# A change to a kernel

A Trainium2 kernel in raw Bass. Each change is traced through the code before it is run; then its result is given, and at the end why.

## The inputs

From the reference program:

~~~python
D_MODEL = 1024
BATCH = 1
SEQ = 512
DEPTH = 2
N_MIXERS = 2
HEAD_DIM_A = 64
DIL_GROUPS = ((128, 1), (512, 4), (2048, 16))
HEADS_PER_GROUP_A = 6
N_HEADS_A = HEADS_PER_GROUP_A * len(DIL_GROUPS)
WIDTH_A = N_HEADS_A * HEAD_DIM_A
N_BUCKETS = 32
T5_MAX_DISTANCE = 1024
N_HEADS_B = 16
QK_NOPE_DIM = 64
QK_ROPE_DIM = 32
V_HEAD_DIM = 64
Q_LORA_RANK = 256
KV_LORA_RANK = 128
WIDTH_B = N_HEADS_B * V_HEAD_DIM
IN_B = Q_LORA_RANK + KV_LORA_RANK + QK_ROPE_DIM + WIDTH_B
ROPE_THETA = 10000.0
Q_BLOCK = 128
DEPTH_A = (DEPTH + N_MIXERS - 1) // N_MIXERS
DEPTH_B = DEPTH // N_MIXERS
DEEPNORM_ALPHA = (2.0 * DEPTH) ** 0.25
DEEPNORM_BETA = (8.0 * DEPTH) ** -0.25
LN_EPS = 1e-5
RMS_EPS = 1e-6
NEG_INF = -1e30
N_META = 16
D_RNN = D_MODEL
LRU_HEADS = 16
LRU_HEAD_DIM = D_RNN // LRU_HEADS
CONV_A = 4
LRU_C = 8.0
D_CONV = D_MODEL
CONV_B = 3
N_GROUPS = 4
EXPERTS_PER_GROUP = 8
N_EXPERTS = N_GROUPS * EXPERTS_PER_GROUP
TOP_K = 2
D_EXPERT = D_MODEL // 2
BLK = 128
def setup_inputs(seed=0):
    out = dict(first_inputs(seed))
    for name, value in second_inputs(seed + 1).items():
        if name != "x":
            out[name + "_2"] = value
    return out
def setup_inputs(seed=0):
    import zlib
    import numpy as np
    out = dict(_drawn_inputs(seed))
    spreads = {}
    factors = {'c': 2.848,
     'rel_bias': 8.0,
     'ada_b': 8.0,
     'a_w_in': 4.845,
     'a_w_out': 6.33,
     'b_w_in': 2.958,
     'b_q_norm': 8.0,
     'b_w_uq': 8.0,
     'b_kv_norm': 8.0,
     'b_w_out': 2.967,
     'lru_conv_b_2': 3.353,
     'lru_b_a_2': 41.419,
     'lru_b_i_2': 21.352,
     'moe_b_group_2': 5.532,
     'moe_b_expert_2': 17.858}
    for name, (base, spread) in spreads.items():
        noise = np.random.default_rng([zlib.crc32(name.encode()), seed]).standard_normal(out[name].shape)
        drawn = base * np.exp(spread * noise) if base else spread * noise
        out[name] = __import__('jax').numpy.asarray(drawn.astype(out[name].dtype))
    for name, factor in factors.items():
        out[name] = (out[name] * factor).astype(out[name].dtype)
    return out
~~~

## The kernel

This version passes the check below. Parts that the changes do not touch are left out, as marked.

~~~python
from collections import deque
from contextlib import ExitStack
import numpy as np
import concourse.bass as bass
from concourse import mybir
F32 = mybir.dt.float32
BF16 = mybir.dt.bfloat16
I32 = mybir.dt.int32
U32 = mybir.dt.uint32
ALU = mybir.AluOpType
ACT = mybir.ActivationFunctionType
AX = mybir.AxisListType
# ... lines 13 to 20 left out
HPG = 6
HD = 64
WA = GROUPS * HPG * HD
GW = HPG * HD
GC = GW // P
NB = 32
# ... lines 27 to 55 left out
def bucket(rel):
    half, exact = NB // 2, NB // 4
# ... lines 58 to 61 left out
def constants():
    d = 255 - np.arange(2 * 256)
    sel = np.zeros((NB + 1, GROUPS, 512), np.float32)
    for g, dil in enumerate(DILS):
# ... lines 66 to 70 left out
        for i in range(512):
            sel[bucket(rel[i]) if ok[i] else NB, g, i] = 1.0
    heads = np.zeros((HPG, GC, P), np.float32)
# ... lines 74 to 78 left out
    cos, sin = np.cos(ang).T, np.sin(ang).T
    rot = np.stack([np.concatenate([cos, cos]), np.concatenate([-sin, sin])], axis=1).astype(np.float32)
    return {"bucket_sel": sel, "head_sel": heads, "rotary": np.tile(rot, (4, 1, 1))}
FIRST_MODS = (0, 2, 1, 3)
LATE_MODS = [(0, 4), (0, 5)] + [(1, s) for s in range(6)]
MOD_AT = (3, 7, 11, 15, 27, 28, 29, 30)
def expert_stream(l):
    out = [("expert", l, (e, w)) for e in range(FIXED) for w in range(2)] + [("expert", l, (e, 2)) for e in range(FIXED)]
    for e in range(FIXED, NE):
        out += [("expert", l, (e, w)) for w in range(2)] + [("expert", l, (e - 1, 2))] * (e > FIXED)
    return out + [("expert", l, (NE - 1, 2))]
def plan_slabs():
    out = [("ada", 0, s) for s in FIRST_MODS]
    for g in range(GROUPS):
        out += [("win_a", 0, (t, g)) for t in range(3)]
        if g == 1:
            out += [("ada", l, s) for l, s in LATE_MODS[:4]]
        if g == 2:
            out += [("ada", l, s) for l, s in LATE_MODS[4:]]
    out += [("win_a", 0, (3, g)) for g in range(GROUPS)]
    out += [("wout_a", 0, s) for s in range(3)]
    out += [("win_b", 0, s) for s in range(3)] + [("ukv", 0, 0), ("uq", 0, 0)]
    out += [("wout_b", 0, s) for s in range(2)]
    out += [("lru_in", 0, s) for s in (0, 2, 1, 3)] + [("lru_out", 0, s) for s in range(2)]
    out += expert_stream(0)
    out += [("sc_in", 0, (t, h)) for h in range(2) for t in (1, 2, 0)] + [("sc_out", 0, s) for s in range(2)]
    out += expert_stream(1)
    return out
STREAM = plan_slabs()
TURN = {k: n for n, k in enumerate(STREAM)}
def place_slabs():
    slot, use, prev, last, ring_at = [], [], [], {}, 0
    for n, (kind, l, at_) in enumerate(STREAM):
        if kind == "expert":
            if n == TURN[("expert", l, (0, 0))]:
                cycle = deque([(ring_at + j) % RING for j in range(RING)] + list(range(RING, SLABS)))
            if cycle[0] == LENT and l == 0 and at_[0] > LAST_LENT:
                cycle.popleft()
            s = cycle[0]
            cycle.rotate(-1)
        else:
            s, ring_at = ring_at, (ring_at + 1) % RING
        slot.append(s)
        prev.append(last.get(s))
        use.append(1 if prev[-1] is None else use[prev[-1]] + 1)
        last[s] = n
    return slot, use, prev
SLOT, USE, PREV = place_slabs()
PROWS = {}
_at = 0
for _n, _k in (("c", 8), ("ada_b", 48), ("qn", 2), ("kvn", 1), ("conv_w", 32), ("conv_b", 8), ("b_a", 8),
               ("b_i", 8), ("lam", 8)):
    PROWS[_n] = _at
    _at += _k
NROWS = _at
SC0 = P
LN0 = SC0 + 24
LNROWS = 80
HEAVY_AT = tuple(range(FIXED, FIXED + 4 * HEAVY, 4))
def expert_ranks():
    light = iter(range(HEAVY, NE - FIXED))
    return [NE - FIXED + s if s < FIXED else HEAVY_AT.index(s) if s in HEAVY_AT else next(light) for s in range(NE)]
RANK = expert_ranks()
def expert_blocks():
    return [(s, RANK[s] + min(RANK[s], HEAVY) + i) for s in range(NE) for i in range(1 + (RANK[s] < HEAVY))]
BLOCKS = expert_blocks()
assert [c for _, c in BLOCKS] == [NBS - FIXED + i for i in range(FIXED)] + [c for g in range(HEAVY) for c in (
    2 * g, 2 * g + 1, *range(2 * HEAVY + 3 * g, 2 * HEAVY + 3 * g + 3))] + list(range(5 * HEAVY, NBS - FIXED))
LENT_BACK = sum(s <= LAST_LENT for s, _ in BLOCKS)
BLOCKS_TO = [sum(s <= t for s, _ in BLOCKS) for t in range(NE)]
assert len(BLOCKS) == NBS and sorted(c for _, c in BLOCKS) == list(range(NBS))
def routers_after(order, hold):
    after = [[order[i - 1]] if i else [] for i in range(len(order))]
    if hold:
        after[1:4] = [], [order[0]], [order[1], order[2]]
    return after
def with_router(out, l, order, hold=False):
    j = []
    for t, done_ in zip(order, routers_after(order, hold)):
        j += [f"{out}_{t}"] + [f"router{l}_{s}" for s in done_]
# ... lines 159 to 166 stand in the diff
    j += [f"fac_{c}" for c in range(9)]
    j += [f"outA_{t}" for t in range(NT)]
    j += [f"lat_{c}" for c in range(3)] + ["kr4", "rms0", "rms1", "lat_3"] + ["gateb1", "sgB_0", "sgB_1"] + [f"vB_{t}" for t in range(NT)]
    j += ["qr_0", "kn_0", "qn_0", "kn_2", "qn_2"]
    j += [f"sgB_{c}" for c in range(2, DC)]
    for h in range(4, HB, 2):
        j += [f"qr_{h}"] * (h % 4 == 0) + [f"kn_{h}", f"qn_{h}"]
    j += [f"outB_{t}" for t in range(NT)]
    for c in range(DC):
        j += [f"uy_{c}", f"ux_{c}"] * (c < WHOLE_LRU) + ([f"ra_{c - 1}", f"ri_{c - 1}"] if c else [])
    j += ["ra_7", "ri_7"]
    j += ["metaC"] + with_router("outC", 0, ORDER_C, hold=True)
    j += ["cg_0", "cv_0"]
    j += with_router("outD", 1, (0, 1, 2, 3))
    return j
# ... lines 182 to 188 stand in the diff
for _i in range(7):
    FILL_A.setdefault(32 + _i * 4 // 7, []).append(f"sgA_{_i}")
for _g in range(2):
    FILL_A[33 + _g] += [f"negmax{_g}", f"den{_g}"]
SEVEN = 7
WHOLE_LRU = 2
LRU_PAIRS = DC - WHOLE_LRU
LRU_DONE, LRU_READ = SEVEN * LRU_PAIRS, 6 * LRU_PAIRS
SC_PAIRS = [p for c in range(DC) for p in [("conv", c)] * (c > 0) + [("gate", c - 1)] * (c % 2)]
SC_PAIR = {p: i for i, p in enumerate(SC_PAIRS)}
JOBS = plan_jobs()
JOB = {n: i for i, n in enumerate(JOBS)}
assert len(JOB) == len(JOBS)
OUT = {n: i for i, n in enumerate(n for n in JOBS if n[:3] == "out")}
UNITS_A = [(0, 2 * c + i, n) for c in range(GC) for n in range(NT) for i in range(2)] + \
    [(g, h, None) for g in (1, 2) for h in range(HPG)]
NUA = len(UNITS_A)
NUB = HB * NT
def unit_b(u):
    return 2 * (u // 8) + u % 2, u % 8 // 2
def pair_ahead(u, at):
    return 2 * (u // 8 + 1) if u >= 8 and u // 8 < HB // 2 - 1 and u % 8 == at else None
def build(nc, a, out):
    with ExitStack() as ctx:
        def sb(name, shape, dt=F32):
            return ctx.enter_context(nc.sbuf_tensor(name, shape, dt))
        def sem(name):
            return ctx.enter_context(nc.semaphore(name))
        ring = sb("ring", [P, RING * SLAB])
        arena = sb("arena", [P, 25600])
        lnp = sb("lnp", [P, 2, D])
        gate_b = arena[:, 5120:6144]
        ident = sb("ident", [P, P])
        ones = sb("ones", [P, P])
        before = sb("before", [P, P], BF16)
        ones_h = sb("ones_h", [P, P], BF16)
        cols = sb("cols", [P, LN0 + LNROWS])
        csilu = sb("csilu", [P, 2, DC])
        fold1 = csilu
        mod = sb("mod", [P, 2, 24])
        lamc = sb("lamc", [P, 4, DC])
        half_b = sb("half_b", [P, 2, DC])
        spec = sb("spec", [P, 64])
        eps_col = spec[:, 63:64]
        expert_of = arena[:, 25552:25584]
        group_of = sb("group_of", [P, NE])
        negm = sb("negm", [P, GROUPS, NT, HPG])
        den = arena[:, 25472:25472 + GROUPS * NT * HPG].rearrange("p (g t h) -> p g t h", g=GROUPS, t=NT)
        nmax = sb("nmax", [P, 8])
        dsum = sb("dsum", [P, 8])
        slot_tok = arena[:, 24784:24784 + NBLK].bitcast(I32)
        half_id = arena[:, 24848:24848 + NBLK].bitcast(I32)
        pair_tok = arena[:, 24904:24904 + NPR].bitcast(I32)
        row_cols = arena[:, 24924:24924 + 4 * DC].rearrange("p (l i c) -> p l i c", l=2, i=2)
        key_bias = sb("key_bias", [P, NE])
        upper = sb("upper", [P, 1])
        empty_row = negm[0:1].rearrange("p g t h -> p (g t h)")[:, 0:NBLK]
        order_i = mod[0:NE].rearrange("p l n -> p (l n)")[:, 0:1].bitcast(I32)
        over_i = sb("over_i", [1, NOVER + 1], I32)
        gates = arena[:, 25584:25594].rearrange("p (k t) -> p k t", k=2)
        ps = ctx.enter_context(nc.psum_tensor("ps", [P, 8, 512], F32))
        def at(o, n):
            return arena[:, o:o + n]
        X = at(0, 5 * D).rearrange("p (t d) -> p t d", d=D)
        HT = at(6144, DC * TM).rearrange("p (c t) -> p c t", t=TM)
        R0 = 10368
        M0 = R0 + 1920
        qkv_at = [0, R0 + 4608]
        oT_a = at(R0, 9 * S).rearrange("p (c t) -> p c t", t=S)
        bias0 = at(R0 + 9216, HPG * 384).rearrange("p (h j) -> p h j", j=384)
        bias12 = [at(R0 + 11520 + 768 * g, HPG * P).rearrange("p (h j) -> p h j", j=P) for g in range(2)]
        scores_sb = [at(R0 + 13056 + 512 * i, 512) for i in range(3)]
        pt_a = [at(4608, 512), at(R0 + 14592, 512), lnp[:, 1, 0:512], lnp[:, 1, 512:D]]
        x_first = at(qkv_at[1], NT * D).rearrange("p (t d) -> p t d", d=D)
        q_g = [at(qkv_at[g % 2], GC * S).rearrange("p (c t) -> p c t", t=S) for g in range(GROUPS)]
        k_g = [at(qkv_at[g % 2] + 1536, GC * S).rearrange("p (c t) -> p c t", t=S) for g in range(GROUPS)]
        v_g = [at(qkv_at[g % 2] + 3072, NT * GW).rearrange("p (t f) -> p t f", f=GW) for g in range(GROUPS)]
        sg_a = at(qkv_at[1], 9 * S).rearrange("p (c t) -> p c t", t=S)
        rows_m = at(R0 + 9216, 3 * S).rearrange("p (g t) -> p g t", t=S)
        rows_d = at(R0 + 10752, 3 * S).rearrange("p (g t) -> p g t", t=S)
# ... lines 269 to 353 left out
        bsel = at(R0 + 1792, 1536).rearrange("p (g i) -> p g i", g=3)
        relb = at(R0 + 3328, 18)
        hsel = lnp[0:HPG, 0, 0:GC * P].rearrange("p (c f) -> p c f", f=P)
# ... lines 357 to 362 left out
        bvec = dram("bias_vectors", [HPG, 3, 512])
# ... lines 364 to 439 left out
        def taken(eng, name):
            eng.wait_ge(proj_free[JOB[name] % 2], JOB[name] // 2 + 1)
# ... lines 442 to 485 left out
        def consumed(turn):
# ... lines 487 to 494 left out
            last = {
                "ada": lambda: f"mod{l}_{s}",
                "win_a": lambda: f"qkv{s[1]}_{(2, 5, 9)[s[0]]}" if s[0] < 3 else f"sgA_{3 * s[1] + 2}",
# ... lines 498 to 646 left out
        def _(pe):
            count = [0]
            def begin(name, ahead=0):
                n = count[0] + ahead
                assert JOBS[n] == name, (JOBS[n], name)
                if n >= 2:
                    pe.wait_ge(proj_free[n % 2], n // 2)
                return ps[:, 2 * (n % 2), :], ps[:, 2 * (n % 2) + 1, :]
            def end(ins):
                ins.then_inc(proj_done, 1)
                count[0] += 1
            def product(dst, pairs):
                for i, (w, m) in enumerate(pairs):
                    ins = pe.matmul(dst, w, m, start=i == 0, stop=i == len(pairs) - 1)
                return ins
# ... lines 662 to 689 left out
                        for s in after[i]:
                            router(s)
                    if hold and i == 2:
                        turn_tile(k, order[1])
                if early:
                    start_early(early, k)
                turn_tile(k, order[-1])
                if router:
                    router(order[-1])
            def router(l):
                def tile(t):
                    n = TURNED[((3, 5)[l], t)]
                    for h in range(2):
                        pe.wait_ge(turn_copied[h], n + 1)
                    pe.wait_ge(rw_in, 16 * 8)
                    b0, _ = begin(f"router{l}_{t}")
                    end(product(b0[0:rows_of(t), 0:36], [(HT[:, k, tokens(t)], rw[:, l, k, :]) for k in range(DC)]))
                return tile
            started = {}
            SPLIT = META + 3 * P
            def chunk(banks, w, cols_, moving, m, lo, hi):
                for b, (s0, s1) in [(banks[0], moving)] if isinstance(moving[0], int) else zip(banks, moving):
                    c0, c1 = max(s0, lo), min(s1, hi)
                    if c0 < c1:
                        ins = product(b[0:m, c0 - s0:c1 - s0], [(w[:, k, cols_], HT[:, k, c0:c1]) for k in range(DC)])
                return ins
            def start_early(jobs, k, t=2, lo=0, hi=SPLIT):
                for h in range(2):
                    pe.wait_ge(turn_copied[h], TURNED[(k, t)] + 1)
                for i, (name, turn, w, cols_, moving) in enumerate(jobs):
                    if lo == 0:
                        landed(pe, turn)
                        started[name] = begin(name, i)
                    chunk(started[name], w, cols_, moving, P, lo, hi)
            def feature_major(name, w, cols_, moving, m=P):
                lo = SPLIT if name in started else 0
                banks = started.pop(name) if name in started else begin(name)
                end(chunk(banks, w, cols_, moving, m, lo, TM))
            WHOLE = (META, TM)
            BOTH = ((0, TM // 2), (TM // 2, TM))
            def out_products(b, h, tile, y, parts, ks):
                r = rows_of(tile)
                for k in ks:
                    w, kk = parts[k]
                    ins = pe.matmul(b[0:r, :], y(k), w[:, kk, 512 * h:512 * h + 512], start=k == 0, stop=k == len(parts) - 1)
                return ins
            def start_out(name, ahead, tile, y, parts, made=None):
                started[name] = begin(name, ahead)
                for k in range(len(parts) - 1):
                    if made:
                        pe.wait_ge(made, k + 1)
                    for h, b in enumerate(started[name]):
                        out_products(b, h, tile, y, parts, (k,))
            def token_major(name, tile, y, parts, middle=None):
                n = len(parts)
                ks = range(n - 1 if name in started else 0, n)
                b0, b1 = started.pop(name) if name in started else begin(name)
                out_products(b0, 0, tile, y, parts, ks).then_inc(half_out, 1)
                if middle:
                    out_products(b1, 1, tile, y, parts, ks[:4])
                    middle()
                    ks = ks[4:]
                end(out_products(b1, 1, tile, y, parts, ks))
            def modulation(l, s):
                acc = slab(TURN[("ada", l, s)])[:, 0:512]
                pe.wait_ge(mod_sum, 6 * l + s + 1)
                b0, _ = begin(f"mod{l}_{s}")
                for m in range(4):
                    ins = pe.matmul(b0[:, m:m + 1], acc[:, P * m:P * (m + 1)], ones[:, 0:1], start=True, stop=True)
                end(ins)
            def gate_rows(l):
                pe.wait_ge(diag_ready, l + 1)
                b0, b1 = begin(f"gateb{l}")
                product(b0, [(ones[:], gate_b[:, 0:512])])
                end(product(b1, [(ones[:], gate_b[:, 512:1024])]))
            pe.wait_ge(pool_set, 3)
            pe.wait_ge(prow_in, 16 * 9)
            b0, _ = begin("params")
            end(pe.transpose(b0[:, 0:NROWS], prow[0:NROWS, :], ident[0:NROWS, 0:NROWS]))
            def tables():
# ... lines 770 to 780 stand in the diff
                if i == 0:
                    pe.wait_ge(csilu_ready, 1)
                landed(pe, turn)
                b0, b1 = begin(name, ahead)
                for k in range(DC):
                    h = k % 2
                    ins = pe.matmul(b0[64 * h:64 * h + 64, :], csilu[:, 1, k:k + 1].to_broadcast([P, 64]), w[:, k, :],
                                    start=k < 2, stop=k >= DC - 2)
                ins.then_inc(mod_row, 1)
                return b1
            def mod_columns(i, b1):
                pe.wait_ge(mod_sum, i + 1)
                for m in range(4):
                    ins = pe.matmul(b1[:, 2 * m:2 * m + 2], mod_rows[i][:, P * m:P * (m + 1)], ident[:, 0:P:64], start=True, stop=True)
                end(ins)
            into = mod_product(0, 0)
            for i in range(1, 4):
                then = mod_product(i, 1)
                mod_columns(i - 1, into)
                into = then
            for t, h in FIRST_TURNS[:2]:
                first_turn(t, h)
            mod_columns(3, into)
            for t, h in FIRST_TURNS[2:]:
                first_turn(t, h)
            def first_queries():
                turn = TURN[("win_a", 0, (0, 0))]
                landed(pe, turn)
                w = shaped(turn, DC, GW)
                banks = [begin("qkv0_0")[0], begin("qkv0_1", 1)[0]]
                for half in range(2):
                    pe.wait_ge(first_act, 2 * half + 2)
                    pe.wait_ge(first_vec, 2 * half + 2)
                    for c in range(2):
                        for k in range(4 * half, 4 * half + 4):
                            ins = pe.matmul(banks[c], w[:, k, P * c:P * (c + 1)], HT[:, k, META:TM], start=k == 0, stop=k == DC - 1)
                        if half:
                            end(ins)
            def qkv(g, i):
                t = 0 if i < 3 else 1 if i < 6 else 2
                turn = TURN[("win_a", 0, (t, g))]
                landed(pe, turn)
                w = shaped(turn, DC, GW)
                if t < 2:
                    c = i - 3 * t
                    feature_major(f"qkv{g}_{i}", w, slice(P * c, P * (c + 1)), WHOLE)
                else:
                    n = i - 6
                    b0, _ = begin(f"qkv{g}_{i}")
                    lhs = [(HT[:, k, META + P * n:META + P * (n + 1)] if g == 0 else
                            HT[:, k, META + n:TM:4]) for k in range(DC)]
                    end(product(b0[:, 0:GW], [(lhs[k], w[:, k, :]) for k in range(DC)]))
            def sg_a_job(c):
                turn = TURN[("win_a", 0, (3, c // 3))]
                landed(pe, turn)
                feature_major(f"sgA_{c}", shaped(turn, DC, GW), slice(P * (c % 3), P * (c % 3 + 1)), WHOLE)
            def rows_job(name):
                g = int(name[-1])
                pe.wait_ge(probs_ready, (24, 30, 36)[g])
                b0, _ = begin(name)
                for n in range(NT):
                    ins = pe.transpose(b0[0:HPG, P * n:P * (n + 1)], (negm if name[0] == "n" else den)[:, g, n, :], ident[:])
                end(ins)
# ... lines 844 to 851 stand in the diff
                for n in (n,) if g == 0 else range(NT):
                    t = slice(P * n, P * (n + 1))
                    k0, k1 = (max(0, n - 1), min(NT, n + 2)) if g == 0 else (n, n + 1)
                    o = 0 if g == 0 else P * n
                    for i in range(2):
                        q, k = (x[g][64 * i:64 * i + 64, c, :] for x in (q_g, k_g))
                        ins = pe.matmul(ps[:, 4 + i, o:o + P * (k1 - k0)], q[:, t], k[:, P * k0:P * k1], start=True, stop=True)
                        if g == 0 or n == NT - 1:
                            ins.then_inc(scores_ready, 1)
            def width_a(u):
                g, _, n = UNITS_A[u]
                return 512 if g else P * (min(NT, n + 2) - max(0, n - 1))
            def turn_probs(u, sp, width):
                pe.wait_ge(probs_ready, u + 1)
                if u >= 2:
                    pe.wait_ge(pt_copied, u - 1)
                b = ps[:, (6, 1)[u % 2], :]
                for i in range(width // P):
                    ins = pe.transpose(b[:, P * i:P * (i + 1)], sp[u % 3][:, P * i:P * (i + 1)], ident[:])
# ... lines 871 to 876 stand in the diff
                    pe.wait_ge(o_copied, pair - 1)
                o = ps[:, (7, 3)[pair % 2], :]
                if g == 0:
                    k0, k1 = max(0, n - 1), min(NT, n + 2)
                    terms = [(P * n, k, P * (k - k0), k == k0, k == k1 - 1) for k in range(k0, k1)]
                else:
                    terms = [(P * k, k, P * k, True, True) for k in range(NT)]
                for q, k, p, first, last in terms:
                    for i in range(2):
                        ins = pe.matmul(o[64 * i:64 * i + 64, q:q + P], v_g[g][:, k, HD * (h + i):HD * (h + i + 1)],
                                        pt_a[(u + i) % 4][:, p:p + P], start=first, stop=last)
                        if k == terms[-1][1]:
                            ins.then_inc(pv_done, 1)
            first_queries()
# ... lines 891 to 896 stand in the diff
                for name in FILL_A.get(u, []):
                    if name[:3] == "qkv":
                        qkv(int(name[3]), int(name[5:]))
                    elif name[:3] == "mod":
                        modulation(int(name[3]), int(name[5:]))
                    elif name == "gateb0":
                        gate_rows(0)
                    elif name[:-1] in ("negmax", "den"):
                        rows_job(name)
                    else:
                        sg_a_job(int(name[4:]))
                if 1 <= u <= NUA:
                    turn_probs(u - 1, scores_sb, width_a(u - 1))
                if u >= 3 and u % 2:
                    pv_a(u - 3)
            rows_job("negmax2")
            rows_job("den2")
            sg_a_job(7)
            sg_a_job(8)
            pe.wait_ge(factors_ready, 1)
            for c in range(9):
                b0, _ = begin(f"fac_{c}")
                end(product(b0, [(hsel[:, c % 3, :], rows_m[0:HPG, c // 3, :])]))
            turns = [TURN[("wout_a", 0, s)] for s in range(3)]
            for t in turns:
                landed(pe, t)
            parts = [(shaped(turns[k // 4], 4 if k < 8 else 1, D), k % 4) for k in range(9)]
            taken(pe, "fac_7")
            taken(pe, "fac_8")
            pe.wait_ge(pt_copied, NUA)
            pe.wait_ge(o_copied, 9)
            t0 = TURN[("win_b", 0, 0)]
            w = shaped(t0, DC, 416)
            out_and_turn(1, range(NT), lambda t, middle: token_major(f"outA_{t}", t, lambda k: oT_a[:, k, P * t:P * (t + 1)], parts, middle),
                         early=[(f"lat_{c}", t0, w, slice(P * c, P * (c + 1)), WHOLE) for c in range(2)])
            ht_wait(pe, 1)
            for c in range(3):
                feature_major(f"lat_{c}", w, slice(P * c, P * c + P), WHOLE)
            b0, _ = begin("kr4")
            for k in range(DC):
                i = ROPE * (k % 4)
                ins = pe.matmul(b0[i:i + ROPE, :], w[:, k, 3 * P:3 * P + ROPE], HT[:, k, META:TM], start=k < 4, stop=k >= 4)
            end(ins)
            pe.wait_ge(lat_sq, 3)
            b0, _ = begin("rms0")
            end(product(b0, [(ones[:], sgB[:, 0, :]), (ones[:], sgB[:, 1, :])]))
            b0, _ = begin("rms1")
            end(product(b0, [(ones[:], sgB[:, 2, :])]))
            pe.wait_ge(fold4_set, 1)
            taken(pe, "kr4")
            b0, _ = begin("lat_3")
            end(product(b0[0:ROPE, :], [(fold4, kr_parts)]))
            gate_rows(1)
            def sg_b_job(c):
                turn = TURN[("win_b", 0, 1 + c // 4)]
                landed(pe, turn)
                feature_major(f"sgB_{c}", shaped(turn, DC, 512), slice(P * (c % 4), P * (c % 4 + 1)), WHOLE)
            for c in range(2):
                sg_b_job(c)
            tkv, tq_ = TURN[("ukv", 0, 0)], TURN[("uq", 0, 0)]
            landed(pe, tkv)
            landed(pe, tq_)
            wkv = slab(tkv)[:, 0:2048]
            wv = wkv.rearrange("p (h x f) -> p h x f", h=HB, x=2)
            wq = shaped(tq_, 2, HB * QW)
            pe.wait_ge(lat_ready, 3)
            for t in range(NT):
                b0, b1 = begin(f"vB_{t}")
                for h, b in enumerate((b0, b1)):
                    ins = pe.matmul(b, latB[:, 2, P * t:P * (t + 1)], wv[:, 8 * h:8 * h + 8, 1, :], start=True, stop=True)
                end(ins)
            def q_parts(name, h, heads, lo, hi):
                b0, _ = begin(name)
                n = hi - lo
                for k in range(2):
                    for i in range(heads):
                        w = wq[:, k, QW * (h + i) + lo:QW * (h + i) + hi]
                        ins = pe.matmul(b0[n * i:n * i + n, :], w, latB[:, k, :], start=k == 0, stop=k == 1)
                end(ins)
            def keys(h):
                if h % 4 == 0:
                    q_parts(f"qr_{h}", h, 4, NOPE, QW)
                b0, _ = begin(f"kn_{h}")
                for i in range(2):
                    ins = pe.matmul(b0[64 * i:64 * i + 64, :], wv[:, h + i, 0, :], latB[:, 2, :], start=True, stop=True)
                end(ins)
# ... lines 983 to 1046 left out
            def lru_gates(c):
                pe.wait_ge(bd_in[c % 2], 16 * 4 * (c // 2 + 1))
                pe.wait_ge(xc_ready, c + 1)
                for i, name in enumerate(("ra", "ri")):
                    b0, b1 = begin(f"{name}_{c}")
                    for h, b in enumerate((b0, b1)):
                        ins = pe.matmul(b[:, 0:264], wa_bd[:, c % 2, i, :], xcs[c % 2][:, 264 * h:264 * h + 264], start=True, stop=True)
                    end(ins)
# ... lines 1055 to 1063 left out
            def lru_products(j):
# ... lines 1065 to 1067 left out
                for i, (w, m, summed) in enumerate(((a11, b11, 0), (a12, b21, 0), (s2, t2, 2), (s1, t1, 1),
# ... lines 1069 to 1083 left out
                    product(lru_bank(j, i), [(w[:, k, :], m[:, k, :]) for k in range(4)]).then_inc(lru_done, 1)
# ... lines 1085 to 1093 left out
            meta_banks = begin("metaC")
# ... lines 1095 to 1100 left out
            def meta_out():
                taken(pe, "metaC")
                pe.wait_ge(fold_meta_set, 1)
                b0, b1 = begin("outC_4")
                pe.matmul(b0[0:META, :], fold_meta, meta_parts[:, 0:512], start=True, stop=True).then_inc(half_out, 1)
                end(pe.matmul(b1[0:META, :], fold_meta, meta_parts[:, 512:D], start=True, stop=True))
# ... lines 1107 to 1111 left out
            end(meta_part(DC - 1))
# ... lines 1113 to 1115 left out
            def route(l):
                tiles = range(5 if l == 0 else 4)
                pe.wait_ge(onehot_ready, l + 1)
                b0, _ = begin(f"ranks{l}")
                for t in tiles:
                    product(b0[:, NE * t:NE * (t + 1)], [(before[:], ohb[:, t, :])] + [(ones_h[:], ohb[:, s, :]) for s in range(t)])
                end(product(b0[:, 160:192], [(ones_h[:], ohb[:, s, :]) for s in tiles]))
                pe.wait_ge(above_ready, l + 1)
                b0, _ = begin(f"order{l}")
                end(product(b0[:, 0:NE], [(ones_h[0:NE, :], above[0:NE, :])]))
                b0, _ = begin(f"table{l}")
# ... lines 1127 to 1133 left out
                end(ins)
# ... lines 1135 to 1246 left out
            def seven_products(j):
# ... lines 1248 to 1250 left out
                for i, (w, m, summed) in enumerate(((a11, b11, 0), (a12, b21, 0), (s2, t2, 2), (s1, t1, 1), (s4, b22, 0),
# ... lines 1252 to 1268 left out
                    product(seven_bank(j, i), [(w[:, k, :], m[:, k, :]) for k in range(4)]).then_inc(seven_done, 1)
# ... lines 1270 to 1317 left out
        def _(act):
# ... lines 1319 to 1327 left out
            taken(act, "params")
# ... lines 1329 to 1337 left out
            act.dma_start(bsel[0:NB + 1, :, :], a["bucket_sel"]).then_inc(consts_in, 16)
            act.dma_start(hsel, a["head_sel"]).then_inc(consts_in, 16)
            act.dma_start(relb[0:NB, :], a["rel_bias"]).then_inc(consts_in, 16)
# ... lines 1341 to 1404 left out
            for h in range(2):
                taken(act, f"mod0_{h}")
                taken(act, f"mod0_{h + 2}")
                for t in (0, 2):
                    first_turn_copy(t, h)
            def qkv_out(g, i):
                name = f"qkv{g}_{i}"
# ... lines 1412 to 1433 left out
            for u in range(NUA + 1):
# ... lines 1435 to 1450 left out
                for name in FILL_A.get(u, []):
                    if name[:3] == "qkv":
# ... lines 1453 to 1460 left out
            act.activation(at(R0 + 9216, 3 * S)[0:HPG, :], at(R0 + 9216, 3 * S)[0:HPG, :], ACT.Exp).then_inc(fac_exp, 1)
# ... lines 1462 to 1658 left out
        def _(vec):
# ... lines 1660 to 1670 left out
            done(vec, "params")
            free(vec.tensor_copy(cols[:, 0:NROWS], job_bank("params", NROWS)), "params")
            taken(vec, "params")
# ... lines 1674 to 1714 left out
            def finish_and_turn(k, order, finish, logits=None, choose=None, hold=False):
                after, pending = routers_after(order, hold), []
                for i, t in enumerate(order):
# ... lines 1718 to 1723 left out
                    if late and i < len(order) - 1:
                        pending.append(late[0])
                        logits(late.pop(0))
                    normalise(k - 1, t)
                    for s in late:
                        logits(s)
                        pending.append(s)
# ... lines 1731 to 1785 left out
            def mod_copy(i):
                vec.wait_ge(mod_row, i + 1)
                vec.tensor_copy(mod_rows[i], job_bank(f"mod0_{FIRST_MODS[i]}")).then_inc(mod_sum, 1)
            def mod_columns(i):
                s = FIRST_MODS[i]
                name, o = f"mod0_{s}", PROWS["ada_b"] + 4 * s
# ... lines 1792 to 1819 left out
            done(vec, "taps")
            free(vec.tensor_copy(cols[:, SC0:LN0 + LNROWS], job_bank("taps", 24 + LNROWS)), "taps")
            for g in range(3):
                done(vec, f"toep{g}")
                free(vec.tensor_copy(brow[0:HPG, g, :], job_bank(f"toep{g}")[0:HPG, :]), f"toep{g}")
# ... lines 1825 to 1855 left out
            def rows_copy(name):
                g = int(name[-1])
                done(vec, name)
                src, d = job_bank(name)[0:HPG, :], (rows_m if name[0] == "n" else rows_d)[0:HPG, g, :]
# ... lines 1860 to 1868 left out
            for u in range(NUA + 2):
# ... lines 1870 to 1875 left out
                for name in FILL_A.get(u, []):
# ... lines 1877 to 1901 left out
            m_, d_, t_, s_ = rows_m[0:HPG], rows_d[0:HPG], rows_t[0:HPG, :], rows_s[0:HPG, :]
# ... lines 1903 to 2083 left out
            def lru_sums(j, steps):
# ... lines 2085 to 2088 left out
                table = ((c11, u, 1), (u, u, 2), (v, u, 3), (u, u, 4), (c22, u, 3), (c21, u, 5), (c12, v, 6))
                for i in steps:
                    to, x, n = table[i]
# ... lines 2092 to 2146 left out
            def route(l):
# ... lines 2148 to 2208 left out
                name = f"table{l}"
# ... lines 2210 to 2414 left out
        def _(pool):
# ... lines 2416 to 2431 left out
            pool.memset(relb[NB:NB + 1, :], NEG).then_inc(prow_set, 1)
# ... lines 2433 to 2446 left out
            landed(pool, TURN[("ada", 0, FIRST_MODS[-1])])
            pool.dma_start(bvec, brow[0:HPG, :, :]).then_inc(bvec_out, 16)
            pool.wait_ge(bvec_out, 16)
            pool.dma_start(bias0, bass.AP(bvec.tensor, 0, [[1, P], [1536, HPG], [1, 384]])).then_inc(toep_in, 16)
            for g in (1, 2):
                pool.dma_start(bias12[g - 1], bass.AP(bvec.tensor, 512 * g + P, [[1, P], [1536, HPG], [1, P]])).then_inc(toep_in, 16)
# ... lines 2453 to 2644 left out
~~~

## The check

Each version is built for the chip and then run in the instruction-level simulator with its race detector on. The run must end, and the outputs must be finite and agree with the reference within bounds. A version can fail by a data race, a semaphore race, a deadlock, NaN or inf, wrong values, a read of memory that it has not written, or a refusal by the build. The simulator fills memory that was never written with NaN and refuses most reads of bytes that still belong to an earlier tile.

## Change 1, to the kernel above

~~~diff
--- before.py
+++ after.py
@@ -159,8 +159,9 @@
     return j + [f"router{l}_{order[-1]}", f"ranks{l}", f"order{l}", f"table{l}"]
 ORDER_C = (0, 4, 1, 2, 3)
 def plan_jobs():
-    j = ["params"] + [f"mod0_{s}" for s in FIRST_MODS] + ["qkv0_0", "qkv0_1", "taps"] + [f"toep{g}" for g in range(3)]
-    j += [f"qkv0_{i}" for i in range(2, 10)]
+    j = ["params"] + [f"mod0_{s}" for s in FIRST_MODS] + ["qkv0_0", "qkv0_1", "taps"]
+    for i in range(2, 10):
+        j += [f"qkv0_{i}"] + [f"toep{i - 2}"] * (i < 5)
     for u in range(36):
         j += FILL_A.get(u, [])
     j += ["negmax2", "den2", "sgA_7", "sgA_8"]
@@ -182,7 +183,7 @@
 FILL_A = {}
 for _i in range(10):
     FILL_A.setdefault(2 + 2 * _i, []).append(f"qkv1_{_i}")
-    FILL_A.setdefault(26 + _i * 4 // 10, []).append(f"qkv2_{_i}")
+    FILL_A.setdefault((26, 26, 27, 28, 28, 29, 30, 30, 31, 31)[_i], []).append(f"qkv2_{_i}")
 for _i, (_l, _s) in enumerate(LATE_MODS):
     FILL_A.setdefault(MOD_AT[_i], []).append(f"mod{_l}_{_s}")
 FILL_A[25] = ["gateb0"]
@@ -770,11 +771,11 @@
                 pe.wait_ge(prow2_in, 16 * 5)
                 b0, _ = begin("taps")
                 end(pe.transpose(b0[:, 0:24 + LNROWS], prow2[0:24 + LNROWS, :], ident[0:24 + LNROWS, 0:24 + LNROWS]))
+            def table(g):
                 pe.wait_ge(consts_in, 48)
                 pe.wait_ge(prow_set, 1)
-                for g in range(3):
-                    b0, _ = begin(f"toep{g}")
-                    end(product(b0[0:HPG, :], [(relb[0:NB + 1, HPG * g:HPG * (g + 1)], bsel[0:NB + 1, g, :])]))
+                b0, _ = begin(f"toep{g}")
+                end(product(b0[0:HPG, :], [(relb[0:NB + 1, HPG * g:HPG * (g + 1)], bsel[0:NB + 1, g, :])]))
             def mod_product(i, ahead):
                 name, turn = f"mod0_{FIRST_MODS[i]}", TURN[("ada", 0, FIRST_MODS[i])]
                 w = shaped(turn, DC, 512)
@@ -844,8 +845,8 @@
             def scores_a(u):
                 g, h, n = UNITS_A[u]
                 if h == 0 and (n or 0) == 0:
-                    taken(pe, f"qkv{g}_8")
-                    taken(pe, f"qkv{g}_9")
+                    taken(pe, f"qkv{g}_4")
+                    taken(pe, f"qkv{g}_5")
                 if u >= 2:
                     pe.wait_ge(scores_read, u)
                 c = h // 2
@@ -871,6 +872,9 @@
                 ins.then_inc(pt_ready, 1)
             def pv_a(u):
                 g, h, n = UNITS_A[u]
+                if h == 0 and (n or 0) == 0:
+                    taken(pe, f"qkv{g}_8")
+                    taken(pe, f"qkv{g}_9")
                 pe.wait_ge(pt_copied, u + 2)
                 pair = 3 * g + h // 2
                 if (n or 0) == 0 and pair >= 2:
@@ -891,6 +895,8 @@
             tables()
             for i in range(2, 10):
                 qkv(0, i)
+                if i < 5:
+                    table(i - 2)
             for u in range(NUA + 2):
                 if u < NUA and u % 2 == 0:
                     scores_a(u)
~~~

### Trace

1. The diff, hunk by hunk.
   - (a) `plan_jobs` moves `toep0..2` between `qkv0_2`, `qkv0_3` and `qkv0_4`. This renumbers the jobs, so the bank pair `n % 2` and the `proj_done`/`proj_free` thresholds change.
   - (b) `FILL_A` moves `qkv2_0..9` from units 26..29 to units 26..31.
   - (c) `tables` keeps only `taps`; a new `table(g)` holds the `consts_in` and `prow_set` waits and one product.
   - (d) `scores_a` takes `qkv{g}_4` and `_5` instead of `_8` and `_9`.
   - (e) `pv_a` gains the takes of `_8` and `_9`.
   - (f) The PE loop calls `table(i - 2)` after `qkv(0, i)` for i < 5.

2. Do list and PE program agree? List: `params` 0, mods 1-4, `qkv0_0` 5, `qkv0_1` 6, `taps` 7, `qkv0_2` 8, `toep0` 9, `qkv0_3` 10, `toep1` 11, `qkv0_4` 12, `toep2` 13, `qkv0_5` 14, and so on to `qkv0_9` 18. The PE runs `tables()` (7), i=2 (8, then 9), i=3 (10, 11), i=4 (12, 13), then i=5..9 (14..18). The assert in `begin` holds for each. The total before unit 0 stays 19. No name appears twice, so `len(JOB) == len(JOBS)` holds.

3. Could the new interleaving lock PE and VectorE? VectorE keeps its order: `taps`, then `done`/`free` for `toep0..2`. `begin(11)` needs `proj_free[1] >= 5`, the frees of 1,3,5,7,9; VectorE frees 9 itself before waiting for 11. `begin(13)` needs 11 freed, likewise. The even side is `qkv0_2..4`: `begin(10)` needs job 8 freed and `begin(12)` needs job 10 freed. If VectorE freed these only after `toep2`, the PE would stop at job 10. The printed evacuation is `def qkv_out(g, i)` on ScalarE, whose fill loop tests `name[:3] == "qkv"`. The lines that call it for group 0, and VectorE's after the toep loop, are left out. With ScalarE freeing them, no cycle forms.

4. Is a shared `proj_free` ambiguous with two engines incrementing it? Each parity has one live job: the PE begins n only after n-2 is freed, and a free follows that job's `done`. Thus the frees of 13 (VectorE) and 15 are ordered through `begin(15)`. Counts stay exact.

5. Are the table operands still intact at their later read? `relb` and `bsel` lie at R0+1792..R0+3346. The `qkv0` copies go to columns 0..4607 and `HT` ends at R0, so neither touches them. `oT_a` does cover them, but its copies follow `pv_a`, which the PE issues after all tables. The `consts_in >= 48` and `prow_set >= 1` waits stand in front of every product. Operands are the same as before: 33 rows, 6 output rows, 512 columns, one bank.

6. Does `scores_a(0)` see all queries and keys? Jobs 12 and 14 are both even: the thresholds are `proj_free[0] >= 7` and `>= 8`. The second proves frees of 0,2,...,14, hence `qkv0_1` through `qkv0_5`. `qkv0_0` is 5, odd, and the PE already passed `begin(7)`, which needs `proj_free[1] >= 3`. All six are covered.

7. Group 2. After the 19 first jobs come ten `qkv1` and four mods (19..32), then `gateb0` 33. Then: unit 26: 34, 35; unit 27: `qkv2_2` 36, mod 37; unit 28: `qkv2_3` 38, `qkv2_4` 39, mod 40; unit 29: `qkv2_5` 41, mod 42; unit 30: `qkv2_6` 43, `qkv2_7` 44, mod 45; unit 31: `qkv2_8` 46, `qkv2_9` 47. `scores_a(30)` stands before the fill of unit 30. It takes 39 and 41, both odd. Is `qkv2_3` (38, even) unproved? `begin(40)` waited for `proj_free[0] >= 20`, the frees of 0..38. That closes it, and 34 and 36 with it. Both taken jobs were issued at units 28 and 29, so the wait has its producers ahead of it.

8. Values for PV. `pv_a(0)` runs at u=3 and takes 17 and 18; between them both parities prove 15 and 16 too. Group 1: `pv_a(24)` at u=27; `qkv1_8` and `_9` were issued at 18 and 20. Group 2: `pv_a(30)` at u=33 takes 46 and 47, issued at 31, which also prove 43 and 44. Only even units reach `pv_a`, and `h == 0` with n zero or None hits 0, 24 and 30 once each.

9. Banks 1 and 3, shared with `turn_probs` and `pv_a`. The feature-major `WHOLE` jobs and tables use only banks 0 and 2. `gateb0` is job 33, banks 2 and 3. Pair 3 writes bank 3 first at u=27 in `pv_a(24)`. `begin(35)` at u=26 waits for 33 freed. The new fill still has two jobs at unit 26, so this holds, with nothing to spare.

10. Overwrites. `qkv2` copies land on group 0's q, k, v at columns 0..4607. The last read is `pv_a(22)` at u=25, and the first new job is at 26; its `done` follows that PE work, as the Trainium skill's TensorE page says matmuls complete in program order. Moving them later cannot bring them closer.

11. Slab ring. Stream turns: `win_a` (0..2, 2) are 14, 15, 16; late mods 17..20. Mod 20 is used at unit 30 while turn 16 is now consumed at unit 31. A ring of four would need 16 consumed to load 20, which would hang. RING is in left-out lines. A slab must hold 8*512 floats, 16 KiB. Arena and `lnp` take 110592 bytes, and the small buffers printed about 4 KiB; against about 208 KiB usable, five slabs fit easily and six just fit. The dense packing into `arena` argues for more than four. With five, load 20 needs turn 15 consumed (`qkv2_5`, unit 29); with six, turn 14. Load 19 needs at most 14. No cycle then.

12. Weighing. Nothing printed is unordered: parity coverage in steps 6 and 7 is closed by earlier `begin` waits. The riskiest new access is `scores_a(30)` reading the keys of `qkv2_3`, closed by `pe.wait_ge(proj_free[n % 2], n // 2)` in `begin` for job 40. What remains is a hang through the ring size or through an unprinted consumer of `qkv0_2`. The forecast is that it passes.

Verdict before the run: it passes the check (chance of passing: 82 in 100).

### Result

The version passed the check. It also gave the right result on a Trainium2 chip.

## Why change 1 passed

A near version deadlocked:

~~~text
DeadlockException: Deadlock detected!
simulate(): machine quiescent with 15 timeline(s) still parked — deadlock:
  Core 0: PE waits for ACT, ACT waits for DVE, DVE waits for PE.
  The program has branches, so an instruction said to be still to come may never run.
  Core 0: PE is stuck at I-2936 (EventSemaphore, just before kernel.py:859): proj_free0 (Sem110) is 22 and must be >= 24. ACT I-12771 (Activation, kernel.py:1425) would add 1, but comes 5 instructions after I-12764, where ACT is stuck; 61 more instructions would add to it.
[cut]
~~~

From that version to this one:

~~~diff
--- before.py
+++ after.py
@@ -184,5 +184,5 @@
 for _i in range(10):
     FILL_A.setdefault(2 + 2 * _i, []).append(f"qkv1_{_i}")
-    FILL_A.setdefault((26, 27, 27, 28, 29, 29, 30, 30, 31, 31)[_i], []).append(f"qkv2_{_i}")
+    FILL_A.setdefault((26, 26, 27, 28, 28, 29, 30, 30, 31, 31)[_i], []).append(f"qkv2_{_i}")
 for _i, (_l, _s) in enumerate(LATE_MODS):
     FILL_A.setdefault(MOD_AT[_i], []).append(f"mod{_l}_{_s}")
@@ -846,6 +846,6 @@
                 g, h, n = UNITS_A[u]
                 if h == 0 and (n or 0) == 0:
-                    taken(pe, f"qkv{g}_8")
-                    taken(pe, f"qkv{g}_9")
+                    taken(pe, f"qkv{g}_4")
+                    taken(pe, f"qkv{g}_5")
                 if u >= 2:
                     pe.wait_ge(scores_read, u)
@@ -873,4 +873,7 @@
             def pv_a(u):
                 g, h, n = UNITS_A[u]
+                if h == 0 and (n or 0) == 0:
+                    taken(pe, f"qkv{g}_8")
+                    taken(pe, f"qkv{g}_9")
                 pe.wait_ge(pt_copied, u + 2)
                 pair = 3 * g + h // 2
~~~

The riskiest place is `scores_a(30)`. The PE issues it before the fill of unit 30, while the change places `qkv2_8` and `qkv2_9` at unit 31. It now takes only `qkv2_4` (job 39, unit 28) and `qkv2_5` (job 41, unit 29), both issued earlier. `qkv2_3` (38) is proved free by `begin` of job 40, which needs `proj_free[0] >= 20`. Values are needed only in `pv_a(30)` at u = 33, where jobs 46 and 47 are taken.

The near version kept `taken(pe, f"qkv{g}_8")` in `scores_a`. `qkv2_8` is job 46, so the threshold is 46 // 2 + 1 = 24. Before the fill of unit 30 its PE had begun jobs up to 42, which gives at most 22 even frees. The message says exactly that: `proj_free0` "is 22 and must be >= 24". Jobs 44 and 46 lay behind the stuck wait in the PE's own program, so ACT and DVE parked in turn.

The rule comes from the code and the message: a wait in an in-order program cannot be met by a job issued after it. Before the change all ten `qkv2` jobs were issued by unit 29, so the old takes were safe.

The trace in hindsight. The forecast was right. Step 7 decided it, with step 8 for the values; their job numbers recount correctly. Step 9 says "this holds, with nothing to spare", which is false: the fill of unit 27 also precedes `pv_a(24)`, so `begin(36)` and `begin(37)` run first too, and job 35 could even have stood in unit 27. Step 3 rests on the left-out calls of `qkv_out`, step 11 on an unprinted RING; the pass settles both doubts about a hang. Step 5 did not place `brow`, whose lines are left out. Step 7 never named the old takes as the hang that this hunk avoids, though its own numbers show it.

To carry over. When jobs are moved later in a hand-ordered PE program, check each PE wait on such a job against the issue position, and check that every operand the shortened wait no longer names is still proved free by a job waited for earlier.
